# A change to a kernel

A Trainium2 kernel in raw Bass. Each change is traced through the code before it is run; then its result is given, and at the end why.

## The inputs

From the reference program:

~~~python
D_MODEL = 1024
BATCH = 1
SEQ = 512
DEPTH = 1
HEAD_DIM = 64
N_META = 16
BLOCK = 128
NEG_INF = -1e30
SWA_WINDOW = 128
SWA_Q_HEADS = 8
SWA_KV_HEADS = 2
SWA_GROUP = SWA_Q_HEADS // SWA_KV_HEADS
FOX_HEADS = 8
LRU_WIDTH = D_MODEL // 2
LRU_BLOCKS = 8
LRU_BLOCK_DIM = LRU_WIDTH // LRU_BLOCKS
CONV_WIDTH = 4
LRU_C = 8.0
REL_BUCKETS = 32
REL_MAX_DIST = 128
D_FF = ((-(-8 * D_MODEL // 3)) + 255) // 256 * 256
N_BRANCH = 3
SPLIT_SIZES = (
    SWA_Q_HEADS * HEAD_DIM,
    SWA_KV_HEADS * HEAD_DIM,
    SWA_KV_HEADS * HEAD_DIM,
    FOX_HEADS * HEAD_DIM,
    FOX_HEADS * HEAD_DIM,
    FOX_HEADS * HEAD_DIM,
    FOX_HEADS,
    LRU_WIDTH,
    LRU_WIDTH,
    N_BRANCH * D_MODEL,
)
IN_COLS = sum(SPLIT_SIZES)
M_HEADS = 4
M_HEAD_DIM = 128
M_WIDTH = M_HEADS * M_HEAD_DIM
CHUNK = 64
D_HEADS = 4
D_HEAD_DIM = 64
D_V_DIM = 2 * D_HEAD_DIM
D_WIDTH = D_HEADS * D_V_DIM
ROPE_THETA = 500000.0
ROPE_DIM = D_HEAD_DIM // 4
Q_BLOCK = 128
N_GROUPS = 4
TOP_K = 2
EPS = 1e-6
def setup_inputs(seed=0):
    out = dict(first_inputs(seed))
    for name, value in second_inputs(seed + 1).items():
        if name != "x":
            out[name + "_2"] = value
    return out
def setup_inputs(seed=0):
    import zlib
    import numpy as np
    out = dict(_drawn_inputs(seed))
    spreads = {}
    factors = {'norm_mix': 3.549,
     'swa_sinks': 64.0,
     'lru_b_r': 8.0,
     'lru_b_i': 8.0,
     'norm1_w_2': 4.739,
     'b_igate_2': 193.353,
     'conv_b_2': 52.608,
     'mlstm_norm_w_2': 18.208,
     'q_norm_w_2': 7.626,
     'k_norm_w_2': 8.0,
     'lam_q1_2': 50.616,
     'lam_k1_2': 50.544,
     'lam_q2_2': 8.0,
     'lam_k2_2': 6.194,
     'subln_w_2': 16.701,
     'b_rg_2': 20.962,
     'b_re_2': 26.088,
     'norm2_w_2': 4.766}
    for name, (base, spread) in spreads.items():
        noise = np.random.default_rng([zlib.crc32(name.encode()), seed]).standard_normal(out[name].shape)
        drawn = base * np.exp(spread * noise) if base else spread * noise
        out[name] = __import__('jax').numpy.asarray(drawn.astype(out[name].dtype))
    for name, factor in factors.items():
        out[name] = (out[name] * factor).astype(out[name].dtype)
    return out
~~~

## The kernel

This version passes the check below. Parts that the changes do not touch are left out, as marked.

~~~python
from contextlib import ExitStack
import numpy as np
import concourse.bass as bass
from concourse import mybir
F32 = mybir.dt.float32
F32R = mybir.dt.float32r
BF16 = mybir.dt.bfloat16
I32 = mybir.dt.int32
U32 = mybir.dt.uint32
ALU = mybir.AluOpType
ACT = mybir.ActivationFunctionType
AX_X = mybir.AxisListType.X
P = 128
D = 1024
KC = D // P
S = 512
M = 16
T = S + M
NB = S // P
DH = 64
W1 = 512
C1 = W1 // P
# ... lines 23 to 25 left out
EPS = 1e-6
SLAB = 2048
RAW, HL, ARAW = 3, 2, 2
BAND = 2 * P
SKEW = 3 * P
NE = 32
NG = 4
EPG = NE // NG
DE = 256
LOST = -1e30
CAP = P // 2
NOV = (2 * S - 1) // (CAP + 1)
BASE = NE // 2 + 1
NPAIR = BASE + NOV - 2
# ... lines 40 to 78 left out
    at, col = 0, {}
    for rows, start in ((ROWS_A, 0), (ROWS_B, P)):
        at = start
# ... lines 82 to 89 left out
    def __call__(self, ins, k=1):
# ... lines 91 to 98 left out
    def slab(name, kind, outs, banks=4):
# ... lines 100 to 111 left out
        slabs.append(dict(name=name, kind=kind, outs=gs, n=n))
# ... lines 113 to 129 left out
        for half in range(2):
# ... lines 131 to 133 left out
    for half in range(2):
        for q in range(2):
            slab(("gate", 2, half, q), "W", feat(("gate", 2), 4 * half + 2 * q, 2, False), 2)
    for half in range(2):
# ... lines 138 to 142 left out
        for _ in range(n):
# ... lines 144 to 161 left out
        for half in range(2):
# ... lines 163 to 166 left out
    for half in range(2):
# ... lines 168 to 171 left out
SLABS, GROUPS, BANK = plan_dense()
SLAB_OF = {s["name"]: s for s in SLABS}
# ... lines 174 to 203 left out
def softmax_units(kind, tiles):
    units = []
    for pair in range(4):
        for i in range(NB):
# ... lines 208 to 212 left out
            for lo, hi in zip(cuts, cuts[1:]):
                for side in range(2):
# ... lines 215 to 220 left out
                        bias = tiles["bias"][:, h, 0:own]
                    else:
# ... lines 223 to 226 left out
                        bias = tiles["bias"][:, h, BAND - (own - first):BAND]
                    keys = tiles["k"][half, pair, first:own] if kind == "fox" else tiles["k"][half, first:own]
                    units.append(dict(kind=kind, pair=pair, side=side, i=i, h=h, q=tiles["q"][half, pair, P * i:P * i + P],
                                      k=keys[:, lo:hi], L=hi - lo,
                                      mask=(own - P - lo) if kind == "fox" and hi == own - first else None,
                                      bias=bias[:, lo:hi], start=lo == 0, end=hi == own - first,
                                      values=[(o - lo, v) for o, v in values if lo <= o < hi]))
    return units
def shared_events():
    mean = dict(ms=1, root=1, rms=1)
    norm = dict(squared=KC, summed=KC, bc=1, **mean)
    split = dict(normed=KC, hi=KC, lo=KC)
# ... lines 239 to 245 stand in the diff
    out = {}
    for family, stages in families:
        before = {}
# ... lines 249 to 252 left out
    for chain, events in CHAINS.items():
# ... lines 254 to 258 left out
CHAINS = dict(
# ... lines 260 to 278 stand in the diff
    ctx = ExitStack()
    with ctx:
        sems, shared = {}, dict(SHARED)
        def S_(name):
            name = shared.get(name, (name, 0))[0]
            if name not in sems:
                sems[name] = ctx.enter_context(nc.semaphore(name))
            return sems[name]
        def when(name, value):
            return S_(name), shared.get(name, (name, 0))[1] + value
        base = (nc.sbuf_base + 63) // 64 * 64
        KB = 1024
        def at(name, kb, shape, dt=F32):
            return nc.alloc_sbuf_tensor_at(name, [P] + list(shape), dt, offset=int(base + kb * KB))[:]
        cst = at("cst", 0, [CTOT])
        pcol = at("pcol", 5.5, [2 * P])
        ones = at("ones", 6.5, [P])
        small = at("small", 7.0, [256])
# ... lines 297 to 303 left out
        rb = at("rb", 9.0, [36])
        stat = at("stat", 9.25, [64])
        hT = at("hT", 10, [KC, S])
# ... lines 307 to 312 left out
        W0 = 99
# ... lines 314 to 338 left out
        merged = at("merged", Z0 + 26.75, [KC, S])
# ... lines 340 to 370 left out
        dP = at("dP", W0 + 60, [2, 2, S])
# ... lines 372 to 406 stand in the diff
        r8 = at("r8", R0 + 10.25, [16, 2, NB])
        later = at("later", R0 + 10.75, [NE])
# ... lines 409 to 411 left out
        gh = at("gh", R0 + 11.0625, [NB, NG])
        eover = at("eover", R0 + 11.125, [NOV + 1], I32)
# ... lines 414 to 421 stand in the diff
        def K(name, w=None):
            return cst[:, CO[name]:CO[name] + (w or CW[name])]
        ident = K("ident")
        wsq = small[:, 208:224].rearrange("p (n j) -> p n j", j=2)
        ada_acc = [K("dist_mask", 256), K("onehot", 256)]
        vfm = [K("dist_mask", 256), K("onehot", 256)]
# ... lines 428 to 433 stand in the diff
            name = s["name"]
# ... lines 435 to 506 left out
        def freed(eng, g):
            b, used = BANK[g]
            eng.wait_ge(*when(f"bank_free{b}", used + 1))
        def merged_at(eng, tag, it):
            if it < KC:
                freed(eng, (("branch" if tag == "m1" else "branch2", 0), it))
# ... lines 513 to 518 stand in the diff
        N_FOX, N_PARTS = len(fox), len(parts)
# ... lines 520 to 591 left out
        def load_expert(sp, t, half, e):
            load_gate_up(sp, t, half, e)
            load_down(sp, t, half, e)
# ... lines 595 to 603 left out
        choice_gap, choice_exp, weight1, weight2 = (r4[:, n, :] for n in (0, 1, 2, 3))
# ... lines 605 to 608 left out
        def _(sp):
# ... lines 610 to 615 left out
            for s in SLABS:
# ... lines 617 to 630 left out
                if s["name"] == ("kf", 1):
                    sp.wait_ge(*when("stage_ready", 8))
                    sp.dma_start(skew.rearrange("(p n) -> p n", p=P), stage.rearrange("p h n -> p (h n)")
                                 ).then_inc(S_("skew_written"), 16)
                if s["name"] == ("branch2", 1, 0):
                    sp.wait_ge(*when("dn_summed", C1))
                    load_expert(sp, 0, 0, 0)
# ... lines 638 to 659 stand in the diff
            with sp.If(more_tiles(sp)):
# ... lines 661 to 663 left out
                for n in range(2):
                    sp.wait_ge(*when(f"y_stored{n}", 16 * len(range(n, NPAIR, 2))))
# ... lines 666 to 675 left out
        def _(pool):
# ... lines 677 to 685 left out
            for g, w in enumerate(("lru_w_r", "lru_w_i")):
                for j in range(2):
                    pool.dma_start(bd[DH * j:DH * j + DH, g, :, DH * j:DH * j + DH],
                                   a[w][0].rearrange("(c j) i o -> j i c o", j=2)[j]).then_inc(S_("bd_landed"), 16)
# ... lines 690 to 692 left out
                                    pattern=[[1, P]], channel_multiplier=-1).then_inc(S_("pool_set"), 1)
# ... lines 694 to 699 stand in the diff
# ... lines 700 to 705 left out
            def scatter(t):
                pool.wait_ge(*when("y_even", t + 1))
                pool.wait_ge(*when("y_odd", t + 1))
# ... lines 709 to 715 stand in the diff
            for t in range(BASE):
# ... lines 717 to 727 left out
        def _(act):
            chain = Count(S_("act_chain"))
            def link(ins):
                chain(ins)
                act.wait_ge(chain.sem, chain.n)
# ... lines 733 to 987 left out
            def evacuate(s, gs):
                k = s["name"][0]
                for g in gs:
# ... lines 991 to 1004 left out
                    elif k == "gate2":
                        b, c = g[0][1], g[1]
# ... lines 1007 to 1012 stand in the diff
# ... lines 1013 to 1042 left out
                    elif k == "qf":
                        act.wait_ge(*when("skew_written", 16))
# ... lines 1045 to 1050 stand in the diff
                if name in LRU_AFTER:
                    lru_gates(LRU_AFTER.index(name))
                if k == "ffu":
                    for c in (2 * name[1], 2 * name[1] + 1):
                        freed(act, ("ffu", c))
                        nc.scalar.activation(FH[:, c, :], ftmp[:, c % 2, :], ACT.Copy).then_inc(S_("f_hi"), 1)
                if k in ("wo", "wo2"):
                    tag = "n_ffn" if k == "wo" else "n_two"
                    for c in (2 * name[1], 2 * name[1] + 1):
                        freed(act, (k, c))
                        if k == "wo2" and c >= 4:
# ... lines 1062 to 1067 stand in the diff
                        c = 2 * name[1] + c + (C1 if k == "km" else 0)
# ... lines 1069 to 1078 left out
            for s in W_SLABS:
# ... lines 1080 to 1103 left out
                elif not any(f[0][0]["h"] <= s["h"] <= f[-1][0]["h"] for f in (MIX_FLOW, FLOW2)):
                    begin(s)
# ... lines 1106 to 1135 stand in the diff
                    act.wait_ge(*when("y_done", t - 1))
                nc.scalar.activation(AT[:, t % 2, :], bank(2, 2 * P), ACT.Copy).then_inc(S_("at_ready"), 1)
# ... lines 1138 to 1164 left out
        def _(dve):
            V = nc.vector
            chain = Count(S_("dve_chain"))
            def link(ins):
                chain(ins)
                dve.wait_ge(chain.sem, chain.n)
# ... lines 1171 to 1271 left out
            def norm_apply(tag, src, gcols, split, out_name=None, shift=None, dst=None):
                dve.wait_ge(*when(tag + "_summed", KC))
                V.tensor_scalar(stat[:, 40:44], bank(4, 4), 1.0 / D, EPS, ALU.mult, ALU.add).then_inc(S_(tag + "_ms"), 1)
                inverse(tag, stat[:, 44:48])
                dve.wait_ge(*when(tag + "_bc", 1))
                for n in range(KC):
                    if split:
                        if n >= 2:
                            dve.wait_ge(*when(tag + "_lo", n - 1))
                        V.scalar_tensor_tensor(nout[:, n % 2, :], src[:, n, :], gcols[:, n:n + 1], bank(5), ALU.mult, ALU.mult
                                               ).then_inc(S_(tag + "_normed"), 1)
                        m = n - 1
                        if m >= 0:
                            norm_lo(tag, m, shift)
                    elif shift is not None:
                        link(V.scalar_tensor_tensor(dst[:, n, :], src[:, n, :], gcols[:, n:n + 1], bank(5), ALU.mult, ALU.mult))
                        V.tensor_scalar(dst[:, n, :], dst[:, n, :], shift[:, n:n + 1], None, ALU.add).then_inc(S_(out_name), 1)
                    else:
                        V.scalar_tensor_tensor(dst[:, n, :], src[:, n, :], gcols[:, n:n + 1], bank(5), ALU.mult, ALU.mult
                                               ).then_inc(S_(out_name), 1)
                if split:
                    norm_lo(tag, KC - 1, shift)
# ... lines 1294 to 1375 left out
                V.tensor_tensor(qkm[:, 0, h, :], bank(4), d, ALU.mult).then_inc(S_("ml_h"), 1)
# ... lines 1377 to 1529 left out
            def ada_sums(s):
# ... lines 1531 to 1536 left out
                for c in range(1, KC):
                    ins = V.scalar_tensor_tensor(acc, w[:, c, :], col("c_2", c), acc, ALU.mult, ALU.add)
                    if c < KC - 1:
# ... lines 1540 to 1545 stand in the diff
                dve.wait_ge(*when("mod_ready", 1))
# ... lines 1547 to 1559 left out
            def begin(s, split=True):
# ... lines 1561 to 1570 left out
                if name == ("ffo", 0):
# ... lines 1572 to 1578 stand in the diff
                if name == ("gate", 0, 0, 0):
# ... lines 1580 to 1587 left out
                if name == ("wo2", 0):
                    for n in range(KC):
# ... lines 1590 to 1595 stand in the diff
            def evacuate(s, gs):
                k = s["name"][0]
                for g in gs:
# ... lines 1599 to 1609 left out
                    elif k == "branch2":
# ... lines 1611 to 1614 left out
                        dst = tile if b else merged2(c)
# ... lines 1616 to 1620 left out
                    elif k in ("wo", "wo2", "ffo"):
                        src = ready(g)
                        n = g[1]
                        if k == "wo2":
                            ins = V.scalar_tensor_tensor(hT[:, n, :], src, gate1[:, n:n + 1], hT[:, n, :], ALU.mult, ALU.add)
# ... lines 1626 to 1631 stand in the diff
                        gg = ("ffg", c)
                        dve.wait_ge(*when(f"bank_free{BANK[gg][0]}", BANK[gg][1] + 1))
                        V.tensor_tensor(ftmp[:, c % 2, :], ftmp[:, c % 2, :], src, ALU.mult).then_inc(S_(f"bank_free{BANK[g][0]}"), 1)
# ... lines 1635 to 1658 left out
            def end(s):
# ... lines 1660 to 1688 left out
                if name == ("if", 0):
# ... lines 1690 to 1695 stand in the diff
                if s["kind"] == "A":
# ... lines 1697 to 1729 left out
                elif not any(f[0][0]["h"] <= s["h"] <= f[-1][0]["h"] for f in FLOWS):
# ... lines 1731 to 1750 stand in the diff
                link(V.tensor_tensor(cand, x, peak.unsqueeze(2).to_broadcast(w), ALU.is_ge))
# ... lines 1752 to 1757 left out
            V.tensor_tensor(gd, gl, gmax.unsqueeze(2).to_broadcast([P, NB, NG]), ALU.subtract).then_inc(S_("group_gap"), 1)
# ... lines 1759 to 1767 left out
            V.tensor_tensor(choice_gap, m2_, m1_, ALU.subtract).then_inc(S_("choice_gap"), 1)
            V.tensor_tensor(both, ohs[:, 0], ohs[:, 1], ALU.add).then_inc(S_("choices"), 1)
# ... lines 1770 to 1815 left out
            link(V.tensor_tensor(ovm, K("expert", NOV).unsqueeze(2).to_broadcast([P, NOV, NE]),
                                 incl.unsqueeze(1).to_broadcast([P, NOV, NE]), ALU.is_ge))
# ... lines 1818 to 1821 left out
            V.tensor_copy(eover[:, 0:NOV], ends).then_inc(S_("overflow_ready"), 1)
# ... lines 1823 to 1825 left out
            V.scalar_tensor_tensor(tok, found, -1.0, gaps, ALU.add, ALU.add).then_inc(S_("tokens_ready"), 1)
            dve.wait_ge(*when("group_exp", 1))
            dve.wait_ge(*when("choice_exp", 1))
            link(V.tensor_reduce(pg, ge, AX_X, ALU.add))
            link(V.tensor_scalar(weight2, choice_exp, 1.0, None, ALU.add))
# ... lines 1831 to 1846 stand in the diff
            def y_copy(t):
# ... lines 1848 to 1850 left out
                V.tensor_copy(Yt[:, t % 2, 512:], bank(5)).then_inc(S_("y_odd"), 1)
# ... lines 1852 to 1861 left out
            dve.wait_ge(*when("g2_even", 1))
            dve.wait_ge(*when("g2_odd", 1))
            for t in range(NB):
                y = yg[:, t, 0:D]
# ... lines 1866 to 1872 stand in the diff
            MM = nc.tensor.matmul
            def take(g):
                b, used = BANK[g]
                if used:
                    pe.wait_ge(*when(f"bank_free{b}", used))
# ... lines 1878 to 1882 left out
            def pieces(s):
# ... lines 1884 to 1935 left out
            def head_sums(tag, src):
                for n in range(C1):
# ... lines 1938 to 1940 left out
                    ins.then_inc(S_(tag + "_summed"), 1)
            def head_spread(tag, b):
                pe.wait_ge(*when(tag + "_rms", 1))
                for c in range(C1):
                    for t in range(NB):
# ... lines 1946 to 1966 stand in the diff
                    ins = MM(bank(6, 1, 2 * i + j), ada_acc[i % 2][:, P * j:P * j + P], ones[:, 0:1], start=True, stop=True)
# ... lines 1968 to 1979 left out
            def ml_spread(h):
# ... lines 1981 to 1985 left out
# ... lines 1986 to 1993 stand in the diff
# ... lines 1994 to 2116 left out
            def mix_piece(at_):
# ... lines 2118 to 2147 left out
                if at_ in t_at:
# ... lines 2149 to 2153 left out
                    for m in (n, n + 1):
                        for j, (lo, v) in enumerate(parts[m]["values"]):
                            ins = nc.tensor.transpose(bank(5 + m % 2, P, P * j), Sb[:, m % 4, lo:lo + P], ident)
# ... lines 2157 to 2167 stand in the diff
            pe.wait_ge(*when("rows_landed", 16 * len(ROWS_A)))
            nc.tensor.transpose(bank(7, na), rowsA[0:na], ident[0:na, 0:na]).then_inc(S_("col_mm"), 1)
# ... lines 2170 to 2243 left out
            def end(s):
                name = s["name"]
# ... lines 2246 to 2255 stand in the diff
                if name == ("xc", 0):
                    pe.wait_ge(*when("params", PARAMS))
                    nc.tensor.transpose(bank(5, nb), rowsB[0:nb], ident[0:nb, 0:nb]).then_inc(S_("col_b_mm"), 1)
# ... lines 2259 to 2275 left out
            for s in SLABS:
# ... lines 2277 to 2313 left out
                elif s["name"][0] == "ffo":
                    begin(s)
# ... lines 2316 to 2370 stand in the diff
            def transpose_act(t):
# ... lines 2372 to 2376 left out
                ins.then_inc(S_("ta_done"), 1)
# ... lines 2378 to 2385 stand in the diff
                    for half in halves(t):
# ... lines 2387 to 2429 left out
~~~

## The check

Each version is built for the chip and then run in the instruction-level simulator with its race detector on. The run must end, and the outputs must be finite and agree with the reference within bounds. A version can fail by a data race, a semaphore race, a deadlock, NaN or inf, wrong values, a read of memory that it has not written, or a refusal by the build. The simulator fills memory that was never written with NaN and refuses most reads of bytes that still belong to an earlier tile.

## Change 1, to the kernel above

~~~diff
--- before.py
+++ after.py
@@ -239,7 +239,7 @@
     families = [
         ("norm", [("n_ffn", dict(norm, **split)), ("n_fin", norm), ("n_one", dict(bc=1, **mean, **split)),
                   ("mn", dict(squared=C1, summed=C1, bc=C1, **mean)),
-                  ("dn", dict(squared=C1, summed=C1, bc=C1, **mean)), ("n_two", norm)]),
+                  ("dn", dict(squared=C1, summed=C1, bc=C1, **mean)), ("n_two", dict(squared=KC, summed=KC, **mean))]),
         ("merge", [("m1", dict(oh=3 * C1, ol=3 * C1, merged=2 * KC, hi=KC, lo=KC)),
                    ("m2", dict(oh=2, ol=2, merged=KC, hi=KC, lo=KC))]),
     ]
@@ -260,19 +260,19 @@
     act_steps=[("rms1", 2), ("identb_ready", 1), ("xt_copied", 8), ("umh_ready", 1), ("lam_exp", 1), ("forget_ln", 1),
                ("lru_tanh", 4), ("lru_sqrt", 4), ("cum_copied", 8), ("f_hi", FC), ("lam_exps", 1),
                ("if_ln", 1), ("if_g4", 1), ("if_ready", 1), ("sincos", 2), ("ml_absden", 4), ("df_out", 4),
-               ("logits_copied", 1), ("h2t_copied", 8), ("choice_exp", 1), ("xtm_even", 4), ("g2_even", 1), ("y1_scaled", 4)],
+               ("xtm_copied", 8), ("h2t_copied", 4), ("choice_exp", 1), ("g2_even", 1), ("y1_scaled", 4)],
     dve_steps=[("xs_ready", 5), ("cols", 1), ("ul_ready", 8), ("um_ready", 1), ("uml_ready", 1),
                ("lam_abs", 1), ("lru_cols", 1), ("cols_b", 1), ("stage_ready", 8), ("conv_ready", 4), ("cum_ready", 2), ("lru_psum_read", 4), ("lru_scanned", 4), ("lru_done", 4),
                ("ada_summed", 24), ("mod_ready", 1), ("lam_prod", 2), ("h_final", 8), ("if_cum", 1),
                ("if_guard", 1), ("if_negm", 1), ("angles", 1), ("ml_h", 4), ("ml_gated", 4), ("qk_roped", 8), ("df_normed", 4),
-               ("h2_ready", 8), ("group_gap", 1), ("choice_gap", 1), ("choices", 1), ("spots_ready", 1),
-               ("overflow_ready", 1), ("tokens_ready", 1), ("choice_weights", 1), ("xtm_odd", 4), ("g2_odd", 1), ("out_ready", 4)],
+               ("router_scaled", 1), ("group_gap", 1), ("choice_gap", 1), ("choices", 1), ("spots_ready", 1),
+               ("overflow_ready", 1), ("tokens_ready", 1), ("choice_weights", 1), ("g2_odd", 1), ("out_ready", 4)],
     pe_steps=[("col_mm", 1), ("us_ready", 8), ("um_mm", 1), ("col_b_mm", 1), ("dist_mm", 8),
               ("lru_mm", 4), ("cum_rows", 8), ("ada_used", 24),
-              ("ffo_used", 10), ("lam_sums", 2), ("if_g", 1), ("if_cols", 1), ("qk_swap", 8), ("router_mm", 1), ("logits_ready", 1),
-              ("h2_major", 8), ("spots_used", 1), ("x_major", 8), ("g2_mm", 1)],
-    sp_moves=[("skew_written", 16), ("sbias_landed", 128), ("h2_stored", 64), ("out_stored", 64)],
-    pool_moves=[("bd_landed", 64), ("pos_landed", 16)],
+              ("ffo_used", 10), ("lam_sums", 2), ("if_g", 1), ("if_cols", 1), ("qk_swap", 8), ("router_mm", 1),
+              ("x_major", 8), ("g2_mm", 1), ("spots_used", 1)],
+    sp_moves=[("skew_written", 16), ("sbias_landed", 128), ("out_stored", 64)],
+    pool_moves=[("bd_landed", 64), ("pos_landed", 16), ("gs_written", 32), ("gs_landed", 32)],
 )
 SHARED = shared_events()
 def build_program(nc, a, out):
@@ -372,35 +372,35 @@
         dPT = at("dPT", W0 + 68, [2, S])
         hsqd = at("hsqd", W0 + 74, [C1, S])
         gsig2 = [at(f"gsig2{n}", W0 + 92.8125 + 8 * n, [4, S]) for n in range(2)]
+        gsT = at("gsT", W0 + 102, [2 * P])
         merged2a = at("merged2a", W0, [4, S])
         merged2b = at("merged2b", W0 + 40, [4, S])
         OH2 = at("OH2", W0 + 8, [C1, S], F32R)
         OL2 = at("OL2", W0 + 16, [C1, S], F32R)
         sq2 = at("sq2", W0, [4, S])
-        WE = [at(f"WE{n}", kb, [KC * 2 * DE + 2 * D]) for n, kb in enumerate((159.8125, 183.8125, 111.8125, 135.8125, 59, 83))]
+        WE = [at(f"WE{n}", kb, [KC * 2 * DE + 2 * D]) for n, kb in enumerate((159.8125, 183.8125, 135.8125, 35, 59, 83))]
         XT = at("XT", 10, [2, KC * P])
         sA = at("sA", 18, [2, DE])
         AT = at("AT", 20, [2, 2 * P])
         g2row = at("g2row", 22, [D])
-        h2t = at("h2t", 26, [NB, D])
         Xg = at("Xg", 26, [2, D])
-        Yt = at("Yt", 34, [2, D])
-        xtm = at("xtm", 42, [NB, D])
-        iota = at("iota", 58, [P])
-        H2 = at("H2", 83, [KC, S])
+        xtm = at("xtm", 111.8125, [NB, D])
+        h2t = at("h2t", 127.8125, [2, D])
+        Yt = at("Yt", 127.8125, [2, D])
+        iota = at("iota", 110.8125, [P])
         yg = at("yg", 159.8125, [NB, 2 * D])
+        T0 = 26
         R0 = 99
-        lgT = at("lgT", R0, [S])
-        lg = at("lg", R0 + 2, [NB, NG + NE])
-        em = at("em", R0 + 2.75, [NB, NE])
-        cnd = at("cnd", R0 + 3.25, [NB, NE])
-        ohs = at("ohs", R0 + 3.75, [2, NB, NE])
-        both = at("both", R0 + 4.75, [NB, NE])
-        inrow = at("inrow", R0, [2 * NB, P])
-        inpair = at("inpair", R0 + 4, [2 * NB, 2, NPAIR])
-        prod = at("prod", R0 + 6, [2, NB, NE])
-        steps7 = at("steps7", R0 + 7, [NE, 7])
-        ovm = at("ovm", R0 + 6, [NOV, NE])
+        lg = at("lg", T0 + 2, [NB, NG + NE])
+        em = at("em", T0 + 2.75, [NB, NE])
+        cnd = at("cnd", T0 + 3.25, [NB, NE])
+        ohs = at("ohs", T0 + 3.75, [2, NB, NE])
+        both = at("both", T0 + 4.75, [NB, NE])
+        inrow = at("inrow", T0, [2 * NB, P])
+        inpair = at("inpair", T0 + 4, [2 * NB, 2, NPAIR])
+        prod = at("prod", T0 + 6, [2, NB, NE])
+        steps7 = at("steps7", T0 + 7, [NE, 7])
+        ovm = at("ovm", T0 + 6, [NOV, NE])
         wr = at("wr", R0 + 8, [KC, NG + NE])
         eN = at("eN", R0 + 9.25, [4, NE])
         r4 = at("r4", R0 + 9.75, [32, NB])
@@ -414,8 +414,8 @@
         tok = at("tok", R0 + 11.25, [2, NPAIR], U32)
         thr = at("thr", R0 + 11.5, [2, 7])
         places = at("places", R0 + 11.5625, [2, NE])
-        ids = at("ids", 58.5, [2 * NB, 2])
-        gaps = at("gaps", 58.625, [2, NPAIR])
+        ids = at("ids", 111.3125, [2 * NB, 2])
+        gaps = at("gaps", 111.375, [2, NPAIR])
         psum = ctx.enter_context(nc.psum_tensor("psum", [P, 8 * 512], F32))[:]
         def bank(b, n=512, at_=0):
             return psum[:, 512 * b + at_:512 * b + at_ + n]
@@ -428,6 +428,7 @@
         def col(name, c=0, n=1):
             return pcol[:, COL[name] + c:COL[name] + c + n]
         h2_dram = nc.dram_tensor("h2_rows", (S, D), F32, kind="Internal").ap()
+        gs_dram = nc.dram_tensor("gain_shift", (2, D), F32, kind="Internal").ap()
         y_dram = nc.dram_tensor("choice_rows", (2 * S, D), F32, kind="Internal").ap()
         skew = nc.dram_tensor("skew", (P * 8 * SKEW,), F32, kind="Internal").ap()
         def slab_dmas(s, dst):
@@ -513,6 +514,7 @@
             else:
                 eng.wait_ge(*when(tag + "_merged", it - KC + 1))
         gain = small[:, 72:80]
+        gain8, shift8 = small[:, 228:236], small[:, 236:244]
         shift1, scale1, gate1, shift2, scale2, gate2 = (mod[:, 8 * i:8 * i + 8] for i in range(6))
         fox = softmax_units("fox", dict(q=QO[:, 1], k=kf, v=vf, vm=vfm, bias=cbias))
         parts = fox + softmax_units("swa", dict(q=QO[:, 0], k=ka, v=va, vm=vam, bias=sbias))
@@ -638,22 +640,19 @@
                 if s["name"] == ("wo2", 2):
                     sp.wait_ge(*when("m2_lo", KC))
                     load_expert(sp, 0, 1, NE // 2)
+                if s["name"] == ("wo2", 3):
                     load_expert(sp, 1, 0, 1)
-                if s["name"] == ("wo2", 3):
-                    load_expert(sp, 1, 1, NE // 2 + 1)
                 if s["name"] == ("qf", 0):
                     sp.wait_ge(*when("skew_written", 16))
                     lines = skew[P - 1:P - 1 + P * (8 * SKEW - 1)].rearrange("(p n) -> p n", p=P)
                     for h in range(8):
                         sp.dma_start(sbias[:, h, :], lines[:, SKEW * h:SKEW * h + BAND]).then_inc(S_("sbias_landed"), 16)
             sp.wait_ge(*when("dense_ready", len(GROUPS)))
+            load_expert(sp, 1, 1, NE // 2 + 1)
             load_expert(sp, 2, 0, 2)
-            for t in range(NB):
-                sp.wait_ge(*when("h2t_copied", 2 * t + 2))
-                sp.dma_start(h2_dram[P * t:P * t + P, :], h2t[:, t, :]).then_inc(S_("h2_stored"), 16)
-            sp.wait_ge(*when("spots_used", 1))
+            sp.wait_ge(*when("n_two_summed", KC))
+            load_expert(sp, 2, 1, NE // 2 + 2)
             sp.wait_ge(*when("overflow_ready", 1))
-            load_expert(sp, 2, 1, NE // 2 + 2)
             for t in range(3, BASE - 1):
                 load_pair(sp, t, (t, t + NE // 2))
             load_pair(sp, BASE - 1, [sp.value_load(eover[0:1, x:x + 1], min_val=0, max_val=NE - 1) for x in range(2)])
@@ -694,6 +693,12 @@
             for n in range(KC):
                 freed(pool, ("ffo", n))
             pool.dma_start(posi, a["positions_2"][0].partition_broadcast(P)).then_inc(S_("pos_landed"), 16)
+            pool.wait_ge(*when("gs_rows", 1))
+            for n in range(2):
+                pool.dma_start(gs_dram[n].rearrange("(c p) -> c p", p=P), gsT[0:KC, P * n:P * n + P]).then_inc(S_("gs_written"), 16)
+            pool.wait_ge(*when("gs_written", 32))
+            for n, x in enumerate((gain8, shift8)):
+                pool.dma_start(x, gs_dram[n].rearrange("(p k) -> p k", p=P)).then_inc(S_("gs_landed"), 16)
             pool.wait_ge(*when("m2_lo", KC))
             for w, c0, n in ((a["w_rg_2"], 0, NG), (a["w_re_2"], NG, NE)):
                 pool.dma_start(wr[:, :, c0:c0 + n], w[0].rearrange("(k p) n -> p k n", p=P)).then_inc(S_("router_landed"), 16)
@@ -709,7 +714,11 @@
                 pool.indirect_dma_start(out=y_dram, out_offset=bass.IndirectOffsetOnAxis(ap=tok[:, 1, t:t + 1], axis=0),
                                         in_=Yt[:, t % 2, :], in_offset=None,
                                         bounds_check=2 * S - 1, oob_is_err=False).then_inc(S_(f"y_stored{t % 2}"), 16)
-            pool.wait_ge(*when("h2_stored", 16 * NB))
+            for t in range(NB):
+                pool.wait_ge(*when("h2t_copied", t + 1))
+                pool.dma_start(h2_dram[P * t:P * t + P, :], h2t[:, t % 2, :]).then_inc(S_(f"h2_stored{t % 2}"), 16)
+            for n in range(2):
+                pool.wait_ge(*when(f"h2_stored{n}", 16 * len(range(n, NB, 2))))
             pool.wait_ge(*when("tokens_ready", 1))
             gather(0)
             gather(1)
@@ -1007,6 +1016,8 @@
                         src = ready(g)
                         if b:
                             merged_at(act, "m2", c)
+                        elif c >= 4:
+                            act.wait_ge(*when("gs_written", 32))
                         copy_out(g, gsig2[c // 4][:, c % 4, :], src, scale=0.5, func=ACT.Tanh)
                     elif k == "ffg":
                         c = g[1]
@@ -1045,6 +1056,10 @@
                         copy_out(g, QO[:, 1, g[1], :], ready(g), scale=-DH ** -0.5)
                     elif k == "qa":
                         copy_out(g, QO[:, 0, g[1], :], ready(g), scale=-DH ** -0.5)
+            def rows_copy(c):
+                act.wait_ge(*when("x_major", c + 1))
+                nc.scalar.activation(xtm[:, :, P * c:P * c + P], bank(6 + c % 2).rearrange("p (t n) -> p t n", t=NB), ACT.Copy
+                                     ).then_inc(S_("xtm_copied"), 1)
             def end(s):
                 name = s["name"]
                 k = name[0]
@@ -1062,6 +1077,8 @@
                             act.wait_ge(*when("n_two_summed", c - 3))
                         sq = merged[:, c, :] if k == "wo" else sq2[:, c % 4, :]
                         nc.scalar.activation(sq, hT[:, c, :], ACT.Square).then_inc(S_(tag + "_squared"), 1)
+                        if k == "wo2" and c:
+                            rows_copy(c - 1)
                 if k in ("qm", "km"):
                     for c in range(2):
                         freed(act, (k, 2 * name[1] + c))
@@ -1106,30 +1123,32 @@
                     evacuate(s, s["outs"])
                     end(s)
             root("n_two", stat[:, 44:48], stat[:, 40:44])
-            act.wait_ge(*when("router_mm", 1))
-            nc.scalar.activation(lgT[0:NG + NE, :], bank(6)[0:NG + NE], ACT.Copy).then_inc(S_("logits_copied"), 1)
-            def h2_copy(v):
-                act.wait_ge(*when("h2_major", v + 1))
-                nc.scalar.activation(h2t[:, v // 2, 512 * (v % 2):512 * (v % 2) + 512], bank(v % 4), ACT.Copy
+            rows_copy(KC - 1)
+            act.wait_ge(*when("xtm_copied", KC))
+            act.wait_ge(*when("n_two_rms", 1))
+            def h2_copy(t):
+                if t >= 2:
+                    act.wait_ge(*when(f"h2_stored{t % 2}", 16 * (t // 2)))
+                nc.scalar.activation(h2t[:, t % 2, :], xtm[:, t, :], ACT.Copy, scale=stat[:, 48 + t:49 + t]
                                      ).then_inc(S_("h2t_copied"), 1)
-            for v in range(NB):
-                h2_copy(v)
+            h2_copy(0)
+            h2_copy(1)
             act.wait_ge(*when("group_gap", 1))
             nc.scalar.activation(ge, gd, ACT.Exp).then_inc(S_("group_exp"), 1)
-            for v in range(NB, 2 * NB):
-                h2_copy(v)
+            h2_copy(2)
+            h2_copy(3)
             act.wait_ge(*when("choice_gap", 1))
             nc.scalar.activation(choice_exp, choice_gap, ACT.Exp).then_inc(S_("choice_exp"), 1)
-            for t in range(NB):
-                act.wait_ge(*when("x_major", 2 * t + 1))
-                nc.scalar.activation(xtm[:, t, 0:512], bank(2 * t % 4), ACT.Copy).then_inc(S_("xtm_even"), 1)
             act.wait_ge(*when("g2_mm", 1))
-            nc.scalar.activation(g2row[:, 0:512], bank(4), ACT.Copy).then_inc(S_("g2_even"), 1)
+            nc.scalar.activation(g2row[:, 0:512], bank(2), ACT.Copy).then_inc(S_("g2_even"), 1)
+            act.wait_ge(*when("gs_landed", 32))
             def xt_copy(t):
                 if t >= 2:
                     act.wait_ge(*when("gu_done", t - 1))
                 act.wait_ge(*when("tx_done", t + 1))
-                nc.scalar.activation(XT[:, t % 2, 0:512], bank(0), ACT.Copy).then_inc(S_("xt_even"), 1)
+                for k in range(4):
+                    nc.scalar.activation(XT[:, t % 2, P * k:P * k + P], bank(0, P, P * k), ACT.Identity, scale=gain8[:, k:k + 1],
+                                         bias=shift8[:, k:k + 1]).then_inc(S_("xt_even"), 1)
             def act_copy(t):
                 act.wait_ge(*when("ta_done", t + 1))
                 if t >= 2:
@@ -1540,6 +1559,22 @@
                         link(ins)
                 ins.then_inc(S_("ada_summed"), 1)
             summed = []
+            def routing_numbers():
+                link(V.tensor_scalar(later, K("expert"), -1000.0, None, ALU.add))
+                link(V.tensor_tensor_scan(iota, ones, ones, -1.0, ALU.mult, ALU.add))
+                link(V.tensor_scalar(thr[:, 0, :], iota[:, 1:8], float(CAP), 0.5, ALU.mult, ALU.add))
+                link(V.tensor_scalar(thr[:, 1, :], thr[:, 0, :], -1.0, None, ALU.add))
+                link(V.tensor_scalar(places[:, 0, :], K("expert"), NE // 2 - 0.5, float(CAP), ALU.is_ge, ALU.mult))
+                link(V.scalar_tensor_tensor(places[:, 1, :], places[:, 0, :], -0.5 * NE / CAP, K("expert"), ALU.mult, ALU.add))
+                for c in range(2):
+                    V.tensor_scalar(ids[:, NB * c:NB * c + NB, 0], K("token"), 1.0, None, ALU.add).then_inc(S_("dve_chain"), 1)
+                    V.tensor_scalar(ids[:, NB * c:NB * c + NB, 1], K("token"), 2.0, c + 1.0, ALU.mult, ALU.add).then_inc(S_("dve_chain"), 1)
+                    chain.n += 2
+            def router_scale():
+                dve.wait_ge(*when("router_shift", 1))
+                link(V.tensor_tensor(rb, bank(7, NG + NE), rb, ALU.add))
+                dve.wait_ge(*when("router_landed", 32))
+                V.tensor_tensor(wr, wr, gain.unsqueeze(2).to_broadcast([P, KC, NG + NE]), ALU.mult).then_inc(S_("router_scaled"), 1)
             def modulation():
                 dve.wait_ge(*when("ada_used", 24))
                 V.tensor_tensor(mod, bank(6, 48), col("b_ada_2", 0, 48), ALU.add).then_inc(S_("mod_ready"), 1)
@@ -1572,7 +1607,7 @@
                     modulation()
                 if name == ("if", 0):
                     two_norms()
-                    link(V.scalar_tensor_tensor(gain, scale2, 1.0, col("norm2_w_2", 0, 8), ALU.add, ALU.mult))
+                    V.scalar_tensor_tensor(gain, scale2, 1.0, col("norm2_w_2", 0, 8), ALU.add, ALU.mult).then_inc(S_("gain_two"), 1)
                     dve.wait_ge(*when("lam_exps", 1))
                     link(V.tensor_tensor(nlam, small[:, 71:72], small[:, 70:71], ALU.subtract))
                     link(V.tensor_scalar(nlam, nlam, -0.2, None, ALU.add))
@@ -1590,6 +1625,7 @@
                         dve.wait_ge(*when("m2_hi", n + 1))
                         V.scalar_tensor_tensor(AL[:, n, :], merged2(n), 0.5, AH[:, n, :].bitcast(F32), ALU.mult, ALU.subtract
                                                ).then_inc(S_("m2_lo"), 1)
+                    routing_numbers()
                 if name == ("qf", 1):
                     for c in range(C1):
                         lru_scan(c)
@@ -1626,6 +1662,8 @@
                         else:
                             ins = V.tensor_tensor(hT[:, n, :], src, hT[:, n, :], ALU.add)
                         ins.then_inc(S_(f"bank_free{BANK[g][0]}"), 1)
+                        if g == ("wo2", 0):
+                            router_scale()
                     elif k == "ffu":
                         c = g[1]
                         src = ready(g)
@@ -1690,6 +1728,9 @@
                     gates_rows()
                 if name == ("qm", 0):
                     gates_maximum()
+                if name == ("km", 0):
+                    dve.wait_ge(*when("gs_turned", 1))
+                    V.tensor_copy(gsT[0:KC, :], bank(7, 2 * P)[0:KC]).then_inc(S_("gs_rows"), 1)
                 if name == ("qm", 1):
                     angles()
             for s in SLABS:
@@ -1731,20 +1772,15 @@
                     begin(s)
                     evacuate(s, s["outs"])
                     end(s)
-            norm_apply("n_two", hT, gain, False, out_name="h2_ready", shift=shift2, dst=H2)
-            link(V.tensor_scalar(later, K("expert"), -1000.0, None, ALU.add))
-            link(V.tensor_tensor_scan(iota, ones, ones, -1.0, ALU.mult, ALU.add))
-            link(V.tensor_scalar(thr[:, 0, :], iota[:, 1:8], float(CAP), 0.5, ALU.mult, ALU.add))
-            link(V.tensor_scalar(thr[:, 1, :], thr[:, 0, :], -1.0, None, ALU.add))
-            link(V.tensor_scalar(places[:, 0, :], K("expert"), NE // 2 - 0.5, float(CAP), ALU.is_ge, ALU.mult))
-            link(V.scalar_tensor_tensor(places[:, 1, :], places[:, 0, :], -0.5 * NE / CAP, K("expert"), ALU.mult, ALU.add))
-            for c in range(2):
-                V.tensor_scalar(ids[:, NB * c:NB * c + NB, 0], K("token"), 1.0, None, ALU.add).then_inc(S_("dve_chain"), 1)
-                V.tensor_scalar(ids[:, NB * c:NB * c + NB, 1], K("token"), 2.0, c + 1.0, ALU.mult, ALU.add).then_inc(S_("dve_chain"), 1)
-                chain.n += 2
-            dve.wait_ge(*when("logits_ready", 1))
+            dve.wait_ge(*when("n_two_summed", KC))
+            V.tensor_scalar(stat[:, 40:44], bank(4, 4), 1.0 / D, EPS, ALU.mult, ALU.add).then_inc(S_("n_two_ms"), 1)
+            dve.wait_ge(*when("n_two_root", 1))
+            V.reciprocal(stat[:, 48:52], stat[:, 44:48]).then_inc(S_("n_two_rms"), 1)
+            dve.wait_ge(*when("n_two_rms", 1))
+            dve.wait_ge(*when("router_mm", 1))
             link(V.tensor_tensor(lg, bank(5, NB * (NG + NE)).rearrange("p (t n) -> p t n", t=NB),
-                                 rb.unsqueeze(1).to_broadcast([P, NB, NG + NE]), ALU.add))
+                                 stat[:, 48:52].unsqueeze(2).to_broadcast([P, NB, NG + NE]), ALU.mult))
+            link(V.tensor_tensor(lg, lg, rb.unsqueeze(1).to_broadcast([P, NB, NG + NE]), ALU.add))
             def best(x, idx, peak, found, cand):
                 w = [P] + list(x.shape[1:])
                 link(V.tensor_reduce(peak, x, AX_X, ALU.max))
@@ -1831,16 +1867,16 @@
             link(V.tensor_tensor(pg, pg, weight2, ALU.mult))
             link(V.reciprocal(weight1, pg))
             V.tensor_tensor(weight2, weight1, choice_exp, ALU.mult).then_inc(S_("choice_weights"), 1)
-            for t in range(NB):
-                dve.wait_ge(*when("x_major", 2 * t + 2))
-                V.tensor_copy(xtm[:, t, 512:], bank((2 * t + 1) % 4)).then_inc(S_("xtm_odd"), 1)
             dve.wait_ge(*when("g2_mm", 1))
-            V.tensor_copy(g2row[:, 512:], bank(5)).then_inc(S_("g2_odd"), 1)
+            V.tensor_copy(g2row[:, 512:], bank(3)).then_inc(S_("g2_odd"), 1)
+            dve.wait_ge(*when("gs_landed", 32))
             def xt_copy(t):
                 if t >= 2:
                     dve.wait_ge(*when("gu_done", t - 1))
                 dve.wait_ge(*when("tx_done", t + 1))
-                V.tensor_copy(XT[:, t % 2, 512:], bank(1)).then_inc(S_("xt_odd"), 1)
+                for k in range(4, KC):
+                    V.tensor_scalar(XT[:, t % 2, P * k:P * k + P], bank(1, P, P * (k - 4)), gain8[:, k:k + 1], shift8[:, k:k + 1],
+                                    ALU.mult, ALU.add).then_inc(S_("xt_odd"), 1)
             def gated(t):
                 dve.wait_ge(*when("silu_ready", t + 1))
                 V.tensor_tensor(sA[:, t % 2, :], sA[:, t % 2, :], bank(3, DE, DE), ALU.mult).then_inc(S_("act_ready"), 1)
@@ -1866,7 +1902,7 @@
                 dve.wait_ge(*when("y1_scaled", t + 1))
                 link(V.scalar_tensor_tensor(y, yg[:, t, D:], weight2[:, t:t + 1], y, ALU.mult, ALU.add))
                 link(V.tensor_tensor(y, y, g2row, ALU.mult))
-                dve.wait_ge(*when("xtm_even", t + 1))
+                dve.wait_ge(*when("xtm_copied", KC))
                 V.tensor_tensor(xtm[:, t, :], xtm[:, t, :], y, ALU.add).then_inc(S_("out_ready"), 1)
         @block.tensor
         def _(pe):
@@ -1946,21 +1982,43 @@
                         ins = MM(bank(b + c, P, P * t), rms16[:, NB * c + t:NB * c + t + 1].to_broadcast([P, P]), ident,
                                  start=True, stop=True)
                     ins.then_inc(S_(tag + "_bc"), 1)
-            def norm_sums(tag, n0, n1):
+            def norm_sums(n0, n1):
                 for n in range(n0, n1):
-                    sq = merged[:, n, :] if tag == "n_ffn" else sq2[:, n % 4, :]
-                    pe.wait_ge(*when(tag + "_squared", n + 1))
+                    pe.wait_ge(*when("n_ffn_squared", n + 1))
                     for t in range(NB):
-                        ins = MM(bank(4, 1, t), sq[:, P * t:P * t + P], ones[:, 0:1], start=n == t == 0,
+                        ins = MM(bank(4, 1, t), merged[:, n, P * t:P * t + P], ones[:, 0:1], start=n == t == 0,
                                  stop=n == KC - 1, skip_group_check=True)
-                    ins.then_inc(S_(tag + "_summed"), 1)
+                    ins.then_inc(S_("n_ffn_summed"), 1)
             def norm_pe(tag):
-                norm_sums(tag, KC - 2, KC)
+                norm_sums(KC - 2, KC)
                 pe.wait_ge(*when(tag + "_summed", KC))
                 pe.wait_ge(*when(tag + "_rms", 1))
                 for t in range(NB):
                     ins = MM(bank(5, P, P * t), stat[:, 44 + t:45 + t].to_broadcast([P, P]), ident, start=True, stop=True)
                 ins.then_inc(S_(tag + "_bc"), 1)
+            def router_shift():
+                pe.wait_ge(*when("router_landed", 32))
+                for c in range(KC):
+                    ins = MM(bank(7, NG + NE), shift2[:, c:c + 1].to_broadcast([P, P]), wr[:, c, :], start=c == 0, stop=c == KC - 1)
+                ins.then_inc(S_("router_shift"), 1)
+            def rows_of(c):
+                if c == 0:
+                    pe.wait_ge(*when("router_scaled", 1))
+                pe.wait_ge(*when("n_two_squared", c + 1))
+                for t in range(NB):
+                    ins = MM(bank(4, 1, t), sq2[:, c % 4, P * t:P * t + P], ones[:, 0:1], start=c == t == 0, stop=c == KC - 1,
+                             skip_group_check=True)
+                ins.then_inc(S_("n_two_summed"), 1)
+                for t in range(NB):
+                    ins = MM(bank(5, NG + NE, (NG + NE) * t), hT[:, c, P * t:P * t + P], wr[:, c, :], start=c == t == 0,
+                             stop=c == KC - 1, skip_group_check=True)
+                if c == KC - 1:
+                    ins.then_inc(S_("router_mm"), 1)
+                if c >= 2:
+                    pe.wait_ge(*when("xtm_copied", c - 1))
+                for t in range(NB):
+                    ins = nc.tensor.transpose(bank(6 + c % 2, P, P * t), hT[:, c, P * t:P * t + P], ident)
+                ins.then_inc(S_("x_major"), 1)
             def ada_columns(i):
                 pe.wait_ge(*when("ada_summed", i + 1))
                 for j in range(2):
@@ -1986,8 +2044,7 @@
                 sel = ident[0:4, h:h + 1].to_broadcast([4, P])
                 MM(bank(6), sel, ifr[0:4, 5, :], start=True, stop=True).then_inc(S_("ml_bc"), 1)
             def ml_guard(h):
-                if h:
-                    pe.wait_ge(*when("ml_h", h))
+                pe.wait_ge(*(when("ml_h", h) if h else when("gs_rows", 1)))
                 sel = ident[0:4, h:h + 1].to_broadcast([4, P])
                 MM(bank(7), sel, ifr[0:4, 6, :], start=True, stop=True).then_inc(S_("ml_guard"), 1)
             def ml_scores(n):
@@ -2157,11 +2214,12 @@
                     ins.then_inc(S_("mix_pt"), 1)
             def ranks():
                 pe.wait_ge(*when("choices", 1))
-                for t in range(NB):
-                    for b in range(t + 1):
-                        MM(bank(7, NE, NE * t), K("strict") if b == t else ones, both[:, b, :], start=b == 0, stop=b == t)
-                for b in range(NB):
-                    ins = MM(bank(7, NE, NE * NB), ones, both[:, b, :], start=b == 0, stop=b == NB - 1)
+                pe.wait_ge(*when("xtm_copied", KC))
+                MM(bank(7, NB * NE), K("strict"), both.rearrange("p t n -> p (t n)"), start=True, stop=False, skip_group_check=True)
+                for b in range(1, NB + 1):
+                    n = NE * (NB + 1 - b)
+                    ins = MM(bank(7, n, NE * b), ones, both.rearrange("p t n -> p (t n)")[:, 0:n], start=False, stop=b == NB,
+                             skip_group_check=True)
                 ins.then_inc(S_("rank_mm"), 1)
             na, nb = sum(n for _, n in ROWS_A), sum(n for _, n in ROWS_B)
             pe.wait_ge(*when("cst_landed", 16))
@@ -2246,10 +2304,15 @@
                 k = name[0]
                 if k in ("ffg", "ffu"):
                     columns_of_pending()
-                if k in ("wo", "wo2") and name[1]:
-                    norm_sums("n_ffn" if k == "wo" else "n_two", 2 * name[1] - 2, 2 * name[1])
+                if k == "wo" and name[1]:
+                    norm_sums(2 * name[1] - 2, 2 * name[1])
                 if name == ("qm", 0):
                     gates_rows()
+                if name == ("km", 0):
+                    pe.wait_ge(*when("gain_two", 1))
+                    for n, x in enumerate((gain, shift2)):
+                        ins = nc.tensor.transpose(bank(7, P, P * n)[0:KC], x, ident)
+                    ins.then_inc(S_("gs_turned"), 1)
                 if name == ("qm", 1):
                     pe.wait_ge(*when("h_final", KC))
                     gates_columns()
@@ -2316,55 +2379,39 @@
                     ffn_out(s)
                 elif not any(f[0][0]["h"] <= s["h"] <= f[-1][0]["h"] for f in FLOWS):
                     begin(s)
-                    for _ in pieces(s):
-                        pass
+                    for j, _ in enumerate(pieces(s)):
+                        if s["name"][0] == "wo2":
+                            i = s["name"][1]
+                            if (i, j) == (0, 1):
+                                router_shift()
+                            if (i, j) == (1, 0):
+                                rows_of(0)
+                            if i and j == 1:
+                                rows_of(2 * i - 1)
+                            if i and j == 2:
+                                rows_of(2 * i)
                     end(s)
-            norm_pe("n_two")
-            pe.wait_ge(*when("router_landed", 32))
+            rows_of(KC - 1)
+            for b in (2, 3):
+                pe.wait_ge(*when(f"bank_free{b}", max(BANK[g][1] + 1 for g in GROUPS if BANK[g][0] == b)))
             for c in range(KC):
-                pe.wait_ge(*when("h2_ready", c + 1))
-                ins = MM(bank(6)[0:NG + NE], wr[:, c, :], H2[:, c, :], start=c == 0, stop=c == KC - 1)
-            ins.then_inc(S_("router_mm"), 1)
-            pe.wait_ge(*when("logits_copied", 1))
-            for t in range(NB):
-                ins = nc.tensor.transpose(bank(5, NG + NE, (NG + NE) * t), lgT[0:NG + NE, P * t:P * t + P],
-                                          ident[0:NG + NE, 0:NG + NE])
-            ins.then_inc(S_("logits_ready"), 1)
-            def token_major(v, src, done):
-                t, half = v // 2, v % 2
-                for j in range(4):
-                    ins = nc.tensor.transpose(bank(v % 4, P, P * j), src[:, 4 * half + j, P * t:P * t + P], ident)
-                ins.then_inc(S_(done), 1)
-            for v in range(2 * NB):
-                if v >= 4:
-                    pe.wait_ge(*when("h2t_copied", v - 3))
-                if v == 4:
-                    ranks()
-                token_major(v, H2, "h2_major")
+                ins = MM(bank(2 + c // 4, P, P * (c % 4)), gate2[:, c:c + 1].to_broadcast([P, P]), ident, start=True, stop=True)
+            ins.then_inc(S_("g2_mm"), 1)
+            ranks()
             pe.wait_ge(*when("spots_ready", 1))
-            pe.wait_ge(*when("logits_copied", 1))
             for n in range(2 * NB):
                 ins = MM(bank(6, 2 * NPAIR), inrow[:, n, :], inpair[:, n].rearrange("p c n -> p (c n)"), start=n == 0,
                          stop=n == 2 * NB - 1)
             ins.then_inc(S_("spots_used"), 1)
-            for v in range(2 * NB):
-                if v < 4:
-                    pe.wait_ge(*when("h2t_copied", 5 + v))
-                else:
-                    pe.wait_ge(*when("xtm_odd" if v % 2 else "xtm_even", v // 2 - 1))
-                token_major(v, hT, "x_major")
-            for c in range(KC):
-                ins = MM(bank(4 + c // 4, P, P * (c % 4)), gate2[:, c:c + 1].to_broadcast([P, P]), ident, start=True, stop=True)
-            ins.then_inc(S_("g2_mm"), 1)
-            pe.wait_ge(*when("xtm_even", NB))
-            pe.wait_ge(*when("xtm_odd", NB))
+            for b in range(2):
+                pe.wait_ge(*when(f"bank_free{b}", max(BANK[g][1] + 1 for g in GROUPS if BANK[g][0] == b)))
             pe.wait_ge(*when("g2_even", 1))
             pe.wait_ge(*when("g2_odd", 1))
             def transpose_rows(t):
                 pe.wait_ge(*when(f"xg_landed{t % 2}", 16 * (t // 2 + 1)))
                 if t:
-                    pe.wait_ge(*when("xt_even", t))
-                    pe.wait_ge(*when("xt_odd", t))
+                    pe.wait_ge(*when("xt_even", 4 * t))
+                    pe.wait_ge(*when("xt_odd", 4 * t))
                 for j in range(KC):
                     ins = nc.tensor.transpose(bank(j // 4, P, P * (j % 4)), Xg[:, t % 2, j::KC], ident)
                 ins.then_inc(S_("tx_done"), 1)
@@ -2378,8 +2425,8 @@
             def gate_up(t):
                 for half in halves(t):
                     pe.wait_ge(*when(f"gu_landed{(2 * t + half) % SLOTS}", 32 * loads_before(t, half)))
-                pe.wait_ge(*when("xt_even", t + 1))
-                pe.wait_ge(*when("xt_odd", t + 1))
+                pe.wait_ge(*when("xt_even", 4 * (t + 1)))
+                pe.wait_ge(*when("xt_odd", 4 * (t + 1)))
                 if t:
                     pe.wait_ge(*when("act_ready", t))
                 for k in range(KC):
~~~

### Trace

1. Hunks in order.
- `shared_events`: `n_two` loses `bc`.
- CHAINS: `act_steps` gains `xtm_copied` 8, and its `h2t_copied` goes from 8 to 4; `dve_steps` gains `router_scaled`; `pe_steps` ends `router_mm` 1, `x_major` 8, `g2_mm` 1, `spots_used` 1; Pool gains `gs_written`, `gs_landed`.
- SBUF: `gsT` is new; WE slots, `xtm`, `h2t`, `Yt`, `iota`, `ids`, `gaps` move; router scratch goes to `T0 = 26`.
- `gs_dram`, `gain8` and `shift8` are new.
- SP: expert loads are reordered.
- Pool: gain/shift round trip through DRAM, and the h2 stores.
- ACT: `gs_written` guard, `rows_copy`, new `h2_copy`, scaled `xt_copy`.
- DVE: `routing_numbers` early, `router_scale`, `gsT` copy, scaled logits, scaled `xt_copy`.
- PE: `router_shift`, `rows_of`, `gs_turned`, shorter `ranks`, new tail.

2. Scratch and WE sums. A WE slot is 8*512+2048 = 6144 floats = 24 KiB. Slots 2 to 5 cover 135.8125–159.8125, 35–59, 59–83 and 83–107. `wr` starts at 107; `places` ends at 110.8125, where `iota` starts; `iota` ends at 111.3125, `ids` at 111.375. NOV = 15 and NPAIR = 30, so `gaps` takes 240 bytes and ends near 111.61. `xtm` is 111.8125–127.8125 and `h2t`/`Yt` 127.8125–135.8125. These late-phase ranges do not overlap, except the intended `h2t`/`Yt` pair.

3. Does a WE load overtake an older reader? Slots 3 and 4 follow `dense_ready`. Slot 5 covers `sq2` at 99–107, and SP now waits `n_two_summed` at KC, which PE raises after its last `sq2` read. Slot 2 is loaded at wo2 3, after SP has waited `m2_lo`; `merged2b` at 139–147 is read by then.

4. `T0` scratch against `Xg` (26–34): `gather(0)` waits `tokens_ready`, after DVE consumed ranks and spots. It also overlays whatever dense data lay at 26; DVE writes `lg` only after the n_two handshakes below. The dense tensors in the omitted declarations are not named here.

5. `Yt` over `h2t`: Pool waits both `h2_stored` counts, 32 each, before the gathers, and expert outputs depend on those gathers. `h2_copy(2)` waits `h2_stored0` ≥ 16, the store of t=0; `h2_copy(3)` waits `h2_stored1` ≥ 16. Two slots, two semaphores: the DMA rule in the Trainium skill (DMA: Bandwidth & Descriptors) that in-flight buffers should not share a count is met.

6. Are `pe_steps` events issued in listed order? `rows_of(0)` to `rows_of(6)` raise `x_major` seven times. Only `rows_of(7)` raises `router_mm`, followed by the eighth `x_major`. The list puts `router_mm` first. `when` adds a base to the value; with cumulative bases B, `router_mm` 1 is B+1 and `x_major` c+1 is B+c+2. So the first `x_major` already meets DVE's `router_mm` wait. This is a real mismatch, to be followed.

7. Does DVE then read bank 5 early? Before it, DVE needs `n_two_root`. ACT runs `root` after `end(("wo2", 3))`, whose last line is `rows_copy(6)`, waiting `when("x_major", 7)` = B+8. Seven `x_major` increments give B+7; the eighth is the `router_mm` increment on the last router matmul. So ACT passes only after that matmul, `root` follows, and DVE's read is ordered through `n_two_root`. The weak wait is covered by another path.

8. The same shift on the copies: `rows_copy(0)` needs two increments, so `rows_of(1)`; `rows_copy(3)` needs five, so `rows_of(4)`; `rows_copy(6)` needs `router_mm`; `rows_copy(7)` needs nine, all of them. Each waits later than its own transposes, never earlier. `g2_mm` is B+10 and `spots_used` B+11, matching the actual totals.

9. Does the lateness deadlock? `rows_of(2)` waits `xtm_copied` 1, which needs `rows_of(1)`: earlier on PE. `rows_of(7)` waits `xtm_copied` 6, so `rows_copy(5)`, needing seven increments, `rows_of(6)`: earlier. `rows_copy(6)` follows square 7 on ACT, so `rows_of(7)` can reach `router_mm` before its own `xtm_copied` wait. At the end of slab 0, `rows_copy(0)` now waits for slab 1 piece 1, where the plain count would wait for slab 1 piece 0. `rows_copy(2)` waits for slab 2 piece 1. Whether PE needs ACT's `begin` of the next slab for those pieces is in omitted lines. The unshifted slab 0 wait already asked for PE work in the next slab. No cycle appears in the printed lines.

10. PSUM of `rows_of`: bank 4 and bank 5 are started once, at c=t=0. The Trainium skill (PSUM) says that a first matmul clears the bits of its whole bank, so other columns overwrite and then accumulate. Transposes alternate banks 6 and 7; `rows_of(c)` waits `xtm_copied` c-1, the copy of c-2 in that bank. Bank 7 also held `router_shift`, but `rows_of(0)` waits `router_scaled`, which follows DVE's read.

11. `ranks`: the first matmul writes columns 0–127; b=1 writes 32–159, b=2 64–159, b=4 128–159. Block 3 gets strict(3) plus blocks 2, 1, 0; block 4 gets blocks 3, 2, 1, 0. Block 4 has clear bits at b=1 and overwrites. The sums equal the old ones. `xtm_copied` KC clears bank 7 of its reader.

12. Gain and shift: PE waits `gain_two`, transposes into bank 7, DVE copies after `gs_turned`, Pool writes after `gs_rows`, and waits `gs_written` 32 before reading. `gs_dram[n]` read as `(p k)` gives feature 8p+k, matching `Xg[:, t % 2, j::KC]`. `ml_guard(0)` waits `gs_rows` before reusing bank 7. `gsT` at 201–202 lies in `gsig2[1]`, and ACT waits `gs_written` before c ≥ 4. Other residents there at km time are not printed.

13. Arithmetic: logits are rms·(h·gain·w) + shift·w + b; `rb` takes shift·w before, and `wr` is scaled after `router_shift` used it. `h2t` holds h·rms, then XT applies gain and shift. This is the old h2. `rb`'s load lies in omitted lines.

14. `xt_even` and `xt_odd` rise four per t; PE waits `4 * t` and `4 * (t + 1)`. Both copiers wait `gs_landed` 32. `gate_up` reuses bank 3 and `transpose_act` bank 2 after `g2_even` and `g2_odd`. `Identity` with two [P,1] operands is legal by the ScalarE page.

15. Weighing: the riskiest item is the misordered `router_mm` in `pe_steps`. It is harmless because `rows_copy(6)`, on the path to `n_two_root`, waits for the very increment DVE should wait for. Next is a possible ACT/PE cycle across slabs through the omitted `begin`, and hidden residents of moved bytes. No printed line yields a failure; the forecast is a pass, with deadlock as the main alternative.

Verdict before the run: it passes the check (chance of passing: 62 in 100).

### Result

The version passed the check. It also gave the right result on a Trainium2 chip.

## Why change 1 passed

A near version failed with a semaphore race:

~~~text
SemaphoreRace: Activation (I-2833) waits for semaphore $152 h2_stored >= 16, which can be met by Pool (I-973) (incremented it to 16) and also by Pool (I-975) (incremented it to 32): on hardware the wait may pass after either.
~~~

From that version to this one:

~~~diff
--- before.py
+++ after.py
@@ -717,6 +717,7 @@
             for t in range(NB):
                 pool.wait_ge(*when("h2t_copied", t + 1))
-                pool.dma_start(h2_dram[P * t:P * t + P, :], h2t[:, t % 2, :]).then_inc(S_("h2_stored"), 16)
-            pool.wait_ge(*when("h2_stored", 16 * NB))
+                pool.dma_start(h2_dram[P * t:P * t + P, :], h2t[:, t % 2, :]).then_inc(S_(f"h2_stored{t % 2}"), 16)
+            for n in range(2):
+                pool.wait_ge(*when(f"h2_stored{n}", 16 * len(range(n, NB, 2))))
             pool.wait_ge(*when("tokens_ready", 1))
             gather(0)
@@ -1128,5 +1129,5 @@
             def h2_copy(t):
                 if t >= 2:
-                    act.wait_ge(*when("h2_stored", 16 * (t - 1)))
+                    act.wait_ge(*when(f"h2_stored{t % 2}", 16 * (t // 2)))
                 nc.scalar.activation(h2t[:, t % 2, :], xtm[:, t, :], ACT.Copy, scale=stat[:, 48 + t:49 + t]
                                      ).then_inc(S_("h2t_copied"), 1)
~~~

The easiest place to break is the two-slot `h2t`. Pool stores slot `t % 2` to `h2_dram`, and `h2_copy(2)` and `h2_copy(3)` overwrite those slots.

The line that keeps this right is `act.wait_ge(*when(f"h2_stored{t % 2}", 16 * (t // 2)))`. For t=2 it asks for `h2_stored0` ≥ 16. Only store 0 can bring that count to 16, because store 2 waits for `h2t_copied` 3, which `h2_copy(2)` raises after the wait. For t=3 it is `h2_stored1` and store 1 in the same way.

The near version had one `h2_stored` and waited for `16 * (t - 1)`, so 16 at t=2. Stores 0 and 1 need only `h2t_copied` 1 and 2, so both can be in flight. The message says so: the wait "can be met by Pool (I-973)" and also by I-975; these are likely stores 0 and 1.

The rule is in the Trainium skill (DMA): one semaphore per in-flight slot, since parts of two transfers can fill one count. The kernel before the change shared `h2_stored` safely: `h2t` had NB slots, and the printed wait asked for the full `16 * NB`. The near version on a chip: not run.

The trace in hindsight. The forecast was right. One sentence of step 8 is too broad: by its own count, `rows_copy(7)` waits for exactly its own transposes, not later than them.

Step 5 decided it: `h2_copy(2)` needs `h2_stored0` ≥ 16, the store of t=0, and there are "Two slots, two semaphores". The recount agrees, with 32 as each final total. The weighing in step 15 passed over this and ranked the order of `router_mm` first.

Steps 6 to 9 assume cumulative bases in `pe_steps`; the body of that loop in `shared_events` is left out, so the shifted counts are a guess. That the list puts `router_mm` before `x_major` while the code raises seven `x_major` first is printed. Steps 4, 9, 12 and 13 also leave points to omitted lines: the dense data at 26, ACT's `begin`, the residents near `gsT` and the load of `rb`. The passing run settles for this run that none of these caused a detected fault; it does not confirm the assumed bases.

To carry over. When a buffer shrinks to fewer slots than there are transfers, check that each slot's reuse wait counts only that slot's DMAs, or that every other increment is ordered after the wait or after the increments it counts, since two DMAs in flight on one semaphore can both meet a partial count.
